# MLP start-up and DMA order: sync queue joins the written-order chain; xmid stores and stream transposes move into the step schedule, and first weight casts move to later steps

A Trainium2 kernel in Tile, reviewed for correctness before it was run.

## The reference

~~~python
import jax, jax.numpy as jnp
from jax import lax
import numpy as np
D_MODEL = 1024
BATCH = 1
SEQ = 512
DEPTH = 2
N_A_LAYERS = DEPTH // 2
N_B_LAYERS = DEPTH - N_A_LAYERS
FOX_HEADS = 16
FOX_HEAD_DIM = D_MODEL // FOX_HEADS
FOX_WIDTH = FOX_HEADS * FOX_HEAD_DIM
FOX_IN_COLS = 3 * FOX_WIDTH + FOX_HEADS
MLA_HEADS = 8
QK_NOPE_DIM = 128
QK_ROPE_DIM = 64
V_HEAD_DIM = 128
Q_LORA_RANK = 384
KV_LORA_RANK = 256
ROPE_BASE = 10000.0
D_FF = 4 * D_MODEL
Q_BLOCK = 128
EPS = 1e-6
kernel_name = "yoco_fox_mla_hybrid"
def rms_norm(x, g):
    xf = x.astype(jnp.float32)
    y = xf * lax.rsqrt(jnp.mean(xf * xf, axis=-1, keepdims=True) + EPS)
    return (y * g.astype(jnp.float32)).astype(x.dtype)
def sq_relu_mlp(h, w_up, w_down):
    return jnp.square(jax.nn.relu(h @ w_up)) @ w_down
def rope_tables(seq_len, dim):
    inv = 1.0 / (ROPE_BASE ** (jnp.arange(0, dim, 2, dtype=jnp.float32) / dim))
    ang = jnp.arange(seq_len, dtype=jnp.float32)[:, None] * inv[None, :]
    return jnp.cos(ang), jnp.sin(ang)
def apply_rope(t, cos, sin):
    cos = cos.astype(t.dtype)
    sin = sin.astype(t.dtype)
    half = t.shape[-1] // 2
    t1, t2 = t[..., :half], t[..., half:]
    return jnp.concatenate([t1 * cos - t2 * sin, t2 * cos + t1 * sin], axis=-1)
def causal_block_attention(logits_fn, q_parts, v):
    B, S = v.shape[0], v.shape[1]
    nb = S // Q_BLOCK
    blocks = tuple(jnp.moveaxis(t.reshape((B, nb, Q_BLOCK) + t.shape[2:]), 1, 0) for t in q_parts)
    kpos = jnp.arange(S)
    def one_block(args):
        i, qb = args
        logits = logits_fn(qb)
        qpos = i * Q_BLOCK + jnp.arange(Q_BLOCK)
        logits = jnp.where(kpos[None, :] <= qpos[:, None], logits, -jnp.inf)
        p = jax.nn.softmax(logits, axis=-1).astype(v.dtype)
        return jnp.einsum('bhqk,bkhd->bqhd', p, v)
    out = lax.map(one_block, (jnp.arange(nb), blocks))
    return jnp.moveaxis(out, 0, 1).reshape((B, S) + out.shape[3:])
def fox_mixer(h, w_in, b_f, w_out):
    B, S, _ = h.shape
    proj = h @ w_in
    q = proj[..., :FOX_WIDTH].reshape(B, S, FOX_HEADS, FOX_HEAD_DIM)
    k = proj[..., FOX_WIDTH:2 * FOX_WIDTH].reshape(B, S, FOX_HEADS, FOX_HEAD_DIM)
    v = proj[..., 2 * FOX_WIDTH:3 * FOX_WIDTH].reshape(B, S, FOX_HEADS, FOX_HEAD_DIM)
    f_logit = proj[..., 3 * FOX_WIDTH:].astype(jnp.float32) + b_f.astype(jnp.float32)
    cum = jnp.cumsum(jax.nn.log_sigmoid(f_logit), axis=1)
    c_keys = jnp.transpose(cum, (0, 2, 1))
    scale = FOX_HEAD_DIM ** -0.5
    def logits_fn(qb):
        q_blk, c_blk = qb
        s = jnp.einsum('bqhd,bkhd->bhqk', q_blk, k, preferred_element_type=jnp.float32) * scale
        return s + jnp.transpose(c_blk, (0, 2, 1))[..., None] - c_keys[:, :, None, :]
    ctx = causal_block_attention(logits_fn, (q, cum), v)
    return ctx.reshape(B, S, FOX_WIDTH) @ w_out
def mla_shared_kv(stream, kv_norm_g, w_kv_a, kv_a_norm_g, w_kv_b, cos, sin):
    B, S, _ = stream.shape
    src = rms_norm(stream, kv_norm_g)
    kv_a = src @ w_kv_a
    c_kv = rms_norm(kv_a[..., :KV_LORA_RANK], kv_a_norm_g)
    k_rope = apply_rope(kv_a[..., KV_LORA_RANK:], cos, sin)
    kv_b = (c_kv @ w_kv_b).reshape(B, S, MLA_HEADS, QK_NOPE_DIM + V_HEAD_DIM)
    k_nope = kv_b[..., :QK_NOPE_DIM]
    v = kv_b[..., QK_NOPE_DIM:]
    return k_nope, k_rope, v
def mla_mixer(h, w_q_a, q_a_norm_g, w_q_b, w_out, k_nope, k_rope, v, cos, sin):
    B, S, _ = h.shape
    c_q = rms_norm(h @ w_q_a, q_a_norm_g)
    q = (c_q @ w_q_b).reshape(B, S, MLA_HEADS, QK_NOPE_DIM + QK_ROPE_DIM)
    q_nope = q[..., :QK_NOPE_DIM]
    q_rope = apply_rope(q[..., QK_NOPE_DIM:], cos[:, None, :], sin[:, None, :])
    scale = (QK_NOPE_DIM + QK_ROPE_DIM) ** -0.5
    def logits_fn(qb):
        qn, qr = qb
        s = jnp.einsum('bqhd,bkhd->bhqk', qn, k_nope, preferred_element_type=jnp.float32)
        s = s + jnp.einsum('bqhr,bkr->bhqk', qr, k_rope, preferred_element_type=jnp.float32)
        return s * scale
    ctx = causal_block_attention(logits_fn, (q_nope, q_rope), v)
    return ctx.reshape(B, S, MLA_HEADS * V_HEAD_DIM) @ w_out
def setup_inputs(seed: int = 0) -> dict:
    key = jax.random.key(seed)
    ks = jax.random.split(key, 24)
    def w(k, shape, fan_in):
        return jax.random.normal(k, shape, jnp.float32) * (fan_in ** -0.5)
    def gain(k, shape):
        return 1.0 + 0.02 * jax.random.normal(k, shape, jnp.float32)
    return {
        "x": jax.random.normal(ks[0], (BATCH, SEQ, D_MODEL), jnp.float32),
        "norm_mix_g": gain(ks[1], (DEPTH, D_MODEL)),
        "norm_ffn_g": gain(ks[2], (DEPTH, D_MODEL)),
        "fox_w_in": w(ks[3], (N_A_LAYERS, D_MODEL, FOX_IN_COLS), D_MODEL),
        "fox_b_f": 1.0 + 0.1 * jax.random.normal(ks[4], (N_A_LAYERS, FOX_HEADS), jnp.float32),
        "fox_w_out": w(ks[5], (N_A_LAYERS, FOX_WIDTH, D_MODEL), FOX_WIDTH),
        "kv_norm_g": gain(ks[6], (D_MODEL,)),
        "mla_w_kv_a": w(ks[7], (D_MODEL, KV_LORA_RANK + QK_ROPE_DIM), D_MODEL),
        "mla_kv_a_norm_g": gain(ks[8], (KV_LORA_RANK,)),
        "mla_w_kv_b": w(ks[9], (KV_LORA_RANK, MLA_HEADS * (QK_NOPE_DIM + V_HEAD_DIM)), KV_LORA_RANK),
        "mla_w_q_a": w(ks[10], (N_B_LAYERS, D_MODEL, Q_LORA_RANK), D_MODEL),
        "mla_q_a_norm_g": gain(ks[11], (N_B_LAYERS, Q_LORA_RANK)),
        "mla_w_q_b": w(ks[12], (N_B_LAYERS, Q_LORA_RANK, MLA_HEADS * (QK_NOPE_DIM + QK_ROPE_DIM)), Q_LORA_RANK),
        "mla_w_out": w(ks[13], (N_B_LAYERS, MLA_HEADS * V_HEAD_DIM, D_MODEL), MLA_HEADS * V_HEAD_DIM),
        "ffn_w_up": w(ks[14], (DEPTH, D_MODEL, D_FF), D_MODEL),
        "ffn_w_down": w(ks[15], (DEPTH, D_FF, D_MODEL), D_FF),
        "final_norm_g": gain(ks[16], (D_MODEL,)),
    }
def reference(x, norm_mix_g, norm_ffn_g, fox_w_in, fox_b_f, fox_w_out, kv_norm_g,
              mla_w_kv_a, mla_kv_a_norm_g, mla_w_kv_b, mla_w_q_a, mla_q_a_norm_g,
              mla_w_q_b, mla_w_out, ffn_w_up, ffn_w_down, final_norm_g):
    S = x.shape[1]
    cos, sin = rope_tables(S, QK_ROPE_DIM)
    k_nope = k_rope = v_shared = None
    for layer in range(DEPTH):
        h = rms_norm(x, norm_mix_g[layer])
        if layer < N_A_LAYERS:
            x = x + fox_mixer(h, fox_w_in[layer], fox_b_f[layer], fox_w_out[layer])
        else:
            b = layer - N_A_LAYERS
            x = x + mla_mixer(h, mla_w_q_a[b], mla_q_a_norm_g[b], mla_w_q_b[b], mla_w_out[b],
                              k_nope, k_rope, v_shared, cos, sin)
        x = x + sq_relu_mlp(rms_norm(x, norm_ffn_g[layer]), ffn_w_up[layer], ffn_w_down[layer])
        if layer == N_A_LAYERS - 1:
            k_nope, k_rope, v_shared = mla_shared_kv(x, kv_norm_g, mla_w_kv_a, mla_kv_a_norm_g,
                                                     mla_w_kv_b, cos, sin)
    return rms_norm(x, final_norm_g)
_drawn_inputs = setup_inputs
def setup_inputs(seed=0):
    import zlib
    import numpy as np
    out = dict(_drawn_inputs(seed))
    spreads = {}
    factors = {'norm_mix_g': 3.684,
     'kv_norm_g': 8.0,
     'mla_kv_a_norm_g': 8.0,
     'mla_q_a_norm_g': 8.0,
     'final_norm_g': 2.848}
    for name, (base, spread) in spreads.items():
        noise = np.random.default_rng([zlib.crc32(name.encode()), seed]).standard_normal(out[name].shape)
        drawn = base * np.exp(spread * noise) if base else spread * noise
        out[name] = __import__('jax').numpy.asarray(drawn.astype(out[name].dtype))
    for name, factor in factors.items():
        out[name] = (out[name] * factor).astype(out[name].dtype)
    return out
~~~

## The kernel before

This version passed the check below.

Parts that the change does not touch are left out, as marked.

~~~python
import math
from contextlib import ExitStack
import numpy as np
import concourse.bass as bass
import concourse.tile as tile
from concourse import mybir
from concourse._compat import with_exitstack
from concourse.masks import make_identity
F32 = mybir.dt.float32
F32R = mybir.dt.float32r
I32 = mybir.dt.int32
AF = mybir.ActivationFunctionType
ALU = mybir.AluOpType
P = 128
D = 1024
S = 512
NB = S // P
KD = D // P
FH = 16
FHD = 64
MH = 8
NOPE = 128
ROPE = 64
KVR = 256
QR = 384
DFF = 4096
EPS = 1e-6
QK_SCALES = (FHD**-0.5, 1.0)
SKEW = 3
FILL1 = (12, 18)
FILL2 = (6, 6)
RP1 = 40
RP2 = 14
RSQRT_BITS = 0x5F3759DF
MASK = -3.0e38
HALF = 512
CHUNKS = 3
PRODUCTS = {
    "q1": ("A11", "B11"),
    "q5": ("S1", "T1"),
    "p6": ("S2", "T2"),
    "x3": ("S4", "B22"),
    "x2": ("A12", "B21"),
    "x4": ("A22", "T4"),
    "p7": ("S3", "T3"),
}
STRAIGHT = {"x2": (0, 0), "x3": (0, 1), "x4": (1, 0)}
PATTERN = "U U q1 U q5 U p6 U x3 U x2 U x4 U p7".split()
CLOSING_PATTERN = "U U q1 U U q5 U p6 U U x3 U x2 p7 x4".split()
V4_BEFORE = (5, 6)
def gain_columns():
    names = [("mix0", 8), ("ffn0", 8), ("kv", 8), ("mix1", 8), ("ffn1", 8), ("kva", 2), ("qa", 3), ("bf", 1)]
    at, out = 0, {}
    for n, w in names:
        out[n] = (at, w)
        at += w
    return out, at
GCOL, NG = gain_columns()
def pieces():
    out = [("f", 128)]
    out += [("qk", 1024)] * 2 + [("v", 1024)] * 4
    for p in range(1, FH // 2):
        out += [("v4", 1024)] * (2 * V4_BEFORE.count(p)) + [("qk", 1024)] * 2
    out += [("fo", 1024)] * 8
    out += [("ffn0", 1024)] * 40
    out += [("ka", 1024)] * 6
    out += [("kvb_v", 1024), ("kvb_n", 1024)] + [("qb_r", 384), ("qb_n", 768)] * 2
    out += [("kvb_n", 1024), ("qb_r", 384), ("qb_n", 768), ("kvb_v", 1024), ("qb_r", 384), ("qb_n", 768)]
# ... lines 69 to 71 left out
PIECES = pieces()
APART = [i for n in ("fo", "mo") for i in [j for j, p in enumerate(PIECES) if p[0] == n][3:5]]
OFFS = np.concatenate([[0], np.cumsum([P * w for _, w in PIECES])]).tolist()
DOWN = OFFS[-1]
@with_exitstack
def trunk(ctx: ExitStack, tc: tile.TileContext, xT, wts, gains, fing, rope, out):
    real = tc.nc
    order = {"on": False, "last": {}}
    class Engine:
        def __init__(self, name):
            self.name, self.engine = name, getattr(real, name)
        def __getattr__(self, op):
            fn = getattr(self.engine, op)
            def call(*args, **kw):
                ins = fn(*args, **kw)
                if order["on"]:
                    before = order["last"].get(self.name)
                    if before is not None:
                        tc.add_manual_dep(
                            ins.ins,
                            before,
                            mybir.DependencyInfo(mybir.DependencyClass.NoSync, mybir.DependencyReason.DATA),
                            reason="as written",
                        )
                    order["last"][self.name] = ins.ins.name
                return ins
            return call
    class Core:
        tensor, vector, scalar = (Engine(n) for n in ("tensor", "vector", "scalar"))
        sync, gpsimd = real.sync, real.gpsimd
    nc = Core()
    const = ctx.enter_context(tc.tile_pool(name="const", bufs=1))
    wpool = ctx.enter_context(tc.tile_pool(name="wpool", bufs=3))
    rp = ctx.enter_context(tc.tile_pool(name="rp", bufs=RP1))
    tp_ = ctx.enter_context(tc.tile_pool(name="tmp", bufs=8))
    small = ctx.enter_context(tc.tile_pool(name="small", bufs=4))
    keep = ctx.enter_context(tc.tile_pool(name="keep", bufs=1, space=bass.MemoryType.DRAM))
    uid = [0]
    psum = {}
    def stage(name, **tags):
        if psum:
            psum["stack"].close()
        psum["stack"] = ExitStack()
        psum["pool"] = psum["stack"].enter_context(
            tc.tile_pool(name=f"ps_{name}", bufs=1, space=bass.MemoryType.PSUM, reuse_waits="tile")
        )
        psum["tags"] = tags
    def nm(s):
        uid[0] += 1
        return f"{s}{uid[0]}"
    def bank(tag, shape=(P, S)):
        return psum["pool"].tile(list(shape), F32, tag=tag, name=nm(tag), bufs=psum["tags"][tag])
    def rt(shape=(P, S)):
        return rp.tile(list(shape), F32R, tag="r", name=nm("r"))
    def tt(shape=(P, S)):
        return tp_.tile(list(shape), F32, tag="t", name=nm("t"))
    def f32(ap):
        return ap.bitcast(F32)
    mm = nc.tensor.matmul
    stage("fox", acc=3, sc=2, tp=3)
    gsb = const.tile([P, NG], F32, name="gsb")
    nc.scalar.dma_start(gsb, gains)
    ident = const.tile([P, P], F32, name="ident")
    make_identity(real, ident)
    ones = const.tile([P, 1], F32, name="ones")
    nc.vector.memset(ones, 1.0)
    warm = const.tile([P, 1], F32, name="warm")
    nc.scalar.copy(warm, ones)
    maskz = const.tile([P, S], F32, name="maskz")
    nc.gpsimd.memset(maskz, 0.0)
    nc.gpsimd.affine_select(
        out=maskz[:, S - P :], in_=maskz[:, S - P :], pattern=[[-1, P]], compare_op=ALU.is_ge, fill=MASK, base=0, channel_multiplier=1
    )
    def g(name, k=0):
        c = GCOL[name][0] + k
        return gsb[:, c : c + 1]
    def split(src, hi=None, lo=None):
        hi = rt() if hi is None else hi
        lo = rt() if lo is None else lo
        nc.scalar.copy(hi, src)
        nc.vector.tensor_tensor(lo, src, f32(hi), op=ALU.subtract)
        return hi, lo
    state = {"next": 0, "ready": {}}
    def emit_piece(n):
        name, w = PIECES[n]
        raw = wpool.tile([P, 1024], F32, tag="raw", name=nm("raw"), bufs=2)
        nc.sync.dma_start(raw[:, :w], wts[OFFS[n] : OFFS[n] + P * w].rearrange("(p w) -> p w", p=P))
        if n in APART:
            his, los = [rt(), rt()], [rt(), rt()]
            for j in range(2):
                split(raw[:, j * S : (j + 1) * S], his[j], los[j])
            state["ready"][n] = [(his[k // 4][:, c], los[k // 4][:, c]) for k in range(KD) for c in [slice(k % 4 * P, k % 4 * P + P)]]
            return
        hi = wpool.tile([P, 1024], F32R, tag="whi", name=nm("whi"))
        lo = wpool.tile([P, 1024], F32R, tag="wlo", name=nm("wlo"))
        if name == "f":
# ... lines 168 to 170 left out
            nc.vector.memset(f32(lo), 0.0)
            nc.scalar.copy(hv[:, :, :FH], rv)
            nc.vector.tensor_tensor(lv[:, :, :FH], rv, f32(hv[:, :, :FH]), op=ALU.subtract)
        else:
# ... lines 175 to 177 left out
    AHEAD = 1
# ... lines 179 to 186 left out
    def three(dst, whi, wlo, xhi, xlo, start, stop, flip=False):
# ... lines 188 to 191 left out
        else:
            mm(dst, whi, xhi, start=start, stop=False)
            mm(dst, whi, xlo, start=False, stop=False)
            mm(dst, wlo, xhi, start=False, stop=stop)
    def blocks(w, nk=KD, at=0):
        if isinstance(w, list):
            return w
        return [tuple(t[:, at + k * P : at + (k + 1) * P] for t in w) for k in range(nk)]
    def linear(dst, w, xs, nk=KD, at=0):
        for k, b in enumerate(blocks(w, nk, at)):
            three(dst, *b, *xs[k], k == 0, k == nk - 1)
    def scaled(x, gname, k):
# ... lines 204 to 206 left out
        return hi, lo
    def square_sum(acc, x, first, sq=None):
        if first:
            nc.scalar.activation(out=acc, in_=x, func=AF.Square)
# ... lines 211 to 220 left out
    def rsqrt_mean(ss, dim, mult=1.0, alone=False):
        nb = ss.shape[-1]
        v, y, a = (small.tile([P, nb], F32, tag=f"rs{j}", name=nm("rs")) for j in range(3))
# ... lines 224 to 244 left out
    def rstd_tile(r, tag="tp"):
        rb = along_tokens(r, tag)
        t = small.tile([P, S], F32, tag="rstd", name=nm("rstd"), bufs=2)
# ... lines 248 to 272 left out
    def soft_step(scs, n, biases):
        m, rs, r = (small.tile([P, 2], F32, tag=f"sm{j}", name=nm("sm"), bufs=4) for j in range(3))
# ... lines 275 to 295 left out
    def attention(pairs, apool, start, scores, values, fill, per_step, out_gen):
        bufs = {}
        def turn(st, e):
            p, i, Ls = st
            if (p, e) not in bufs:
                bufs[p, e] = [apool.tile([P, 13, P], F32R, tag=t, name=nm(t), bufs=3) for t in ("pth", "ptl")]
# ... lines 302 to 337 left out
    with ExitStack() as fx:
        vpool = fx.enter_context(tc.tile_pool(name="fox_v", bufs=12))
        apool = fx.enter_context(tc.tile_pool(name="fox_a", bufs=2))
        dpool = fx.enter_context(tc.tile_pool(name="fox_d", bufs=1, space=bass.MemoryType.DRAM))
# ... lines 342 to 361 left out
        rstd = rstd_tile(r)
        def qk_parts(pp, scale):
            t = tt()
            nc.vector.scalar_tensor_tensor(out=t, in0=pp, scalar=scale, in1=rstd, op0=ALU.mult, op1=ALU.mult)
# ... lines 366 to 375 left out
        def value_parts(q, tb, src):
            vt = vpool.tile([P, 4, 2, FHD], F32R, tag="v", name=nm("v"))
# ... lines 378 to 383 left out
        def forget_sums():
# ... lines 385 to 401 left out
            csc = dpool.tile([FH, S], F32, name="csc")
# ... lines 403 to 433 left out
        def start(p):
            if p:
                fill.until(("qk", p))
            for q in (p, p + 1):
                if q < FH // 2 and q not in nbs:
                    nb = apool.tile([P, 2, S], F32, tag="nb", name=nm("nb"))
                    nc.sync.dma_start(nb, csc[2 * q : 2 * q + 2, :].partition_broadcast(P))
                    nbs[q] = nb
        def scores(p, i):
            n = (i + 1) * P
            q = slice(i * P, n)
            (qh, ql), (kh, kl) = qk[p]
            scs = [bank("sc"), bank("sc")]
            for a, b2, st, sp in ((qh, kh, True, False), (qh, kl, False, False), (ql, kh, False, True)):
                for e in range(2):
# ... lines 449 to 454 left out
        def values(p, e, pth, ptl):
# ... lines 456 to 460 left out
            hd = 2 * p + e
            cx = bank("tp")
            for j in range(NB):
                w = v2[hd // 4, j][:, hd % 4].rearrange("p a d -> p (a d)")
                mm(cx[:, j * P :], w, pth[:, 4 * j : 3 * j + 4, :], start=j == 0, stop=False)
                mm(cx[:, j * P :], w, ptl[:, 4 * j : 3 * j + 4, :], start=False, stop=j == NB - 1)
            own = slice(e * FHD, (e + 1) * FHD)
            oth = slice((1 - e) * FHD, (2 - e) * FHD)
            nc.scalar.copy(cs[own], cx[oth])
            nc.vector.tensor_tensor(cs[own], cs[own], cx[own], op=ALU.add)
            whole[0] += e
        whole = [0]
# ... lines 473 to 486 left out
        def out_gen(tags):
            return out_begin("fo", tags, outs, lambda: whole[0], ctx_part)
        fill.add("out", out_gen(["acc"] * 3))
        fill.run(12)
        attention(FH // 2, apool, start, scores, values, fill, FILL1, out_gen)
        fill.until("out2")
        split_ctx(FH // 2 - 1)
    def out_proj(name, ctxs, res, outs):
        acc = tt()
        for f in range(KD):
            xf = f32(rt())
            nc.sync.dma_start(xf, res[:, f, :])
            if f < len(outs):
                op, w = outs[f]
                three(op, *w[KD - 1], *ctxs[KD - 1], False, True)
            else:
                op = bank("acc")
                linear(op, piece(name), ctxs)
            nc.vector.tensor_tensor(xf, xf, op, op=ALU.add)
            square_sum(acc, xf, f == 0)
            x.append(xf)
        return acc
    x = []
    acc = out_proj("fo", [parts[k] for k in range(KD)], xT, outs)
    def ffn(acc, layer, tokens, tail, begin=None):
        gname = f"ffn{layer}"
        base = DOWN + layer * (2 * CHUNKS) * HALF * D
        first = [n for n, _ in PIECES].index(gname)
        assert state["next"] == first, (state["next"], first)
        with ExitStack() as fs:
            rawp = fs.enter_context(tc.tile_pool(name="mlp_raw", bufs=8, reuse_waits="tile"))
            sp = fs.enter_context(tc.tile_pool(name="mlp_s", bufs=4, reuse_waits="tile"))
            h = [scaled(x[k], gname, k) for k in range(KD)]
            if begin:
                begin()
            s, quads, s1, held, filled = {}, {}, {}, {}, set()
            norm = {}
            seq = [("U", n) for n in range(8)]
            for c in range(CHUNKS):
                n = 8 * (c + 1)
                for what in CLOSING_PATTERN if c == CHUNKS - 1 else PATTERN:
                    if what == "U":
                        seq.append(("U", n))
                        n += 1
                    else:
                        seq += [(what, 2 * c), (what, 2 * c + 1)]
                assert n == 8 * (c + 2)
            due = {}
            def at(step, rank, fn, *args):
                due.setdefault(max(step, -8), []).append((rank, len(due.get(max(step, -8), [])), fn, args))
            posted = {n: m + 1 for m, (what, n) in enumerate(seq) if what == "U"}
            def sub(out, a, b):
                nc.vector.tensor_tensor(out, a, b, op=ALU.subtract)
            whole, los = {}, {}
            def w_cast(m, src, own):
                if own:
                    hi = wpool.tile([P, 1024], F32R, tag="whi", name=nm("whi"))
                    nc.scalar.copy(hi, src())
                    whole[m] = (hi,)
                else:
                    whole[m] = (rt(), rt())
                    for j in range(2):
                        nc.scalar.copy(whole[m][j], src()[:, j * S : (j + 1) * S])
            def w_low(m, src):
                hi = whole[m]
                if len(hi) == 1:
                    lo = wpool.tile([P, 1024], F32R, tag="wlo", name=nm("wlo"))
                    sub(lo, src(), f32(hi[0]))
                    los[m] = [(hi[0][:, j * S : (j + 1) * S], lo[:, j * S : (j + 1) * S]) for j in range(2)]
                else:
                    los[m] = []
                    for j in range(2):
# ... lines 559 to 562 left out
            def load(n):
                raws[n] = wpool.tile([P, 1024], F32, tag="raw", name=nm("raw"), bufs=2)
                nc.sync.dma_start(raws[n], wts[OFFS[n] : OFFS[n] + P * 1024].rearrange("(p w) -> p w", p=P))
            def quad(hf, a, b):
                t = quads[hf, a, b] = rawp.tile([P, 2 * S], F32, tag="q", name=nm("q"))
                o = base + (hf * 4 + a * 2 + b) * P * 2 * S
                nc.sync.dma_start(t, wts[o : o + P * 2 * S].rearrange("(p w) -> p w", p=P))
            def up_mm(m, n):
                up = held["up", n] = bank("up")
                for k in range(KD):
                    hi, lo = (t[:, k % 4 * P : k % 4 * P + P] for t in los[m][k // 4])
                    three(up, hi, lo, *h[k], k == 0, k == KD - 1)
                if n == 0:
                    rs = norm["rs"] = rstd_of(acc, D, tag="go")
                    r2 = norm["r2"] = small.tile([P, NB], F32, tag="r2", name=nm("r2"))
                    nc.gpsimd.tensor_tensor(r2, rs, rs, op=ALU.mult)
                if n == 2 and layer == 0:
                    norm["row"] = rstd_tile(norm["rs"], "go")
            def up_post(n):
                hf, j = divmod(n, HALF // P)
                if j == 0:
                    s[hf] = sp.tile([P, HALF // P, S], F32, tag="s", name=nm("s"))
                dst, up = s[hf][:, j, :], held.pop(("up", n))
                if layer == 0 and hf >= 2 * CHUNKS:
                    nc.vector.scalar_tensor_tensor(out=dst, in0=up, scalar=0.0, in1=norm["row"], op0=ALU.max, op1=ALU.mult)
                else:
                    nc.scalar.activation(out=dst, in_=up, func=AF.Relu)
                nc.scalar.activation(out=dst, in_=dst, func=AF.Square)
            def right(hf, kind):
                q = {f"B{a + 1}{b + 1}": quads.get((hf, a, b)) for a in range(2) for b in range(2)}
                return q["B11" if kind in ("T1", "T2", "T4") else "B12" if kind == "T3" else kind]
            def right_sum(hf, kind):
                b11, b12, b21, b22 = (quads.get((hf, a, b)) for a in range(2) for b in range(2))
# ... lines 596 to 601 left out
            def left_sum(hf, kind):
                a = lefts(hf)
                if kind == "S1":
                    s1[hf] = sp.tile([P, 2, S // 2], F32, tag="s1", name=nm("s1"), bufs=2)
# ... lines 606 to 608 left out
                elif kind == "S4":
                    sub(s1[hf], a["A12"], s1[hf])
                else:
                    sub(a["A21"], a["A11"], a["A21"])
            acts = {}
            def s_cast(m, hf, kind):
                hi = tt([P, 2, S // 2]).bitcast(F32R)
                nc.scalar.copy(hi, left(hf, kind))
                acts[m] = [hi]
            def s_low(m, hf, kind):
# ... lines 619 to 621 left out
            def down_mm(m, to, hf):
                kept = to[0] == "p"
                begin, end = (hf == 0, hf == 2 * CHUNKS - 1) if kept else (hf % 2 == 0, hf % 2 == 1)
                if begin:
                    held[to, "bank"] = [bank("keep" if kept else "go") for _ in range(2)]
                lhi, llo = acts.pop(m)
                for b in range(2):
                    t = slice(b * P, (b + 1) * P)
                    for j in range(2):
                        three(held[to, "bank"][b], *los[m][j], lhi[:, j, t], llo[:, j, t], begin and j == 0, end and j == 1, flip=True)
            def add_to(tb, o, src):
                dst, r = tokens[tb][o], norm["r2"][:, tb : tb + 1]
                if layer == 0 and (tb, o) not in filled:
                    nc.vector.tensor_scalar_mul(dst, src, r)
                    filled.add((tb, o))
                else:
                    nc.vector.scalar_tensor_tensor(out=dst, in0=src, scalar=r, in1=dst, op0=ALU.mult, op1=ALU.add)
            def down_post(to):
                for b in range(2):
                    z = held[to, "bank"][b]
                    if to in STRAIGHT:
                        ta, o = STRAIGHT[to]
                        add_to(2 * ta + b, o, z)
                    elif (to, b) not in held:
                        held[to, b] = f32(rt())
                        nc.scalar.copy(held[to, b], z)
                    else:
                        nc.vector.tensor_tensor(held[to, b], held[to, b], z, op=ALU.add)
            def combine(b, part):
# ... lines 651 to 653 left out
                if part == "u2":
                    u2 = held["u2", b] = tt()
                    add(u2, q1, held["p6", "bank"][b])
                elif part == "u3":
                    u3 = held["u3", b] = tt()
                    add(u3, held["u2", b], held["p7", "bank"][b])
                elif part == "c11":
                    add_to(b, 0, q1)
                elif part == "c21":
                    add_to(2 + b, 0, held["u3", b])
                elif part == "v":
                    add(held["u2", b], held["u2", b], q5)
                elif part == "c12":
                    add_to(b, 1, held["u2", b])
                elif part == "u4":
                    add(held["u3", b], held["u3", b], q5)
                else:
                    add_to(2 + b, 1, held["u3", b])
            for m, (what, n) in enumerate(seq):
                own = m % 2 == 0
                if what == "U":
                    if n == 0:
                        parts_ = state["ready"].pop(first)
                        los[0] = [tuple(t[:, j * S : (j + 1) * S] for t in parts_) for j in range(2)]
                    else:
                        src = lambda i=first + n: raws[i]
                        at(m - 8, 9, load, first + n)
                        at(m - 5, 6, w_cast, m, src, own)
                        at(m - 4, 3, w_low, m, src)
                    at(m, 0, up_mm, m, n)
                    at(m + 1, 1, up_post, n)
                    continue
                lk, rk = PRODUCTS[what]
                ready = max(posted[4 * n + j] for j in range(4))
                for key in {"q1": ["00"], "q5": ["01"], "p6": ["11"], "x2": ["10"]}.get(what, []):
                    at(m - 10, 9, quad, n, int(key[0]), int(key[1]))
                if rk[0] == "T":
                    at(m - 6, 4, right_sum, n, rk)
                if lk[0] == "S":
                    assert ready <= m - 4
                    at(max(m - 6, ready), 4.5, left_sum, n, lk)
                src = lambda n=n, rk=rk: right(n, rk)
                at(m - 5, 6, w_cast, m, src, own)
                at(m - 4, 3, w_low, m, src)
                assert ready <= m - 3
                at(max(m - 4, ready), 5, s_cast, m, n, lk)
                at(max(m - 3, ready + 1), 2, s_low, m, n, lk)
                at(m, 0, down_mm, m, what, n)
                if n % 2 and what[0] != "p":
                    at(m + 1, 1, down_post, what)
            tail(len(seq), max(posted.values()), at, locals())
            for step in sorted(due):
                order["on"] = True
                for _, _, fn, args in sorted(due[step], key=lambda d: d[:2]):
                    fn(*args)
            order["on"] = False
            order["last"].clear()
        state["next"] = first + [n for n, _ in PIECES].count(gname)
    stage("mlp0", up=2, go=2, keep=4)
    xmid = keep.tile([P, KD, S], F32, name="xmid")
    for k in range(KD):
        nc.sync.dma_start(xmid[:, k, :], x[k])
    xkeep = keep.tile([P, KD, S], F32, name="xkeep")
    ytok = [[f32(rt()) for _ in range(2)] for _ in range(NB)]
    xnew, hk, hm = {}, {}, {}
    closing = {}
    def close_feature(f):
        if not closing:
            closing["acc"] = tt()
        hk[f] = scaled(xnew[f], "kv", f)
        square_sum(closing["acc"], xnew[f], f == 0)
        hm[f] = scaled(xnew[f], "mix1", f)
        nc.sync.dma_start(xkeep[:, f, :], xnew[f])
    def by_features(e, after, at, fn):
        s, los, load, w_cast, w_low, first, combine = (fn[n] for n in ("s", "los", "load", "w_cast", "w_low", "first", "combine"))
        sh, sl, dn, turned, lows = {}, {}, {}, {}, []
        raws = fn["raws"]
        def hidden(k):
            return s[2 * CHUNKS + k // 4][:, k % 4, :]
        def cast(k):
            sh[k] = rt()
            nc.scalar.copy(sh[k], hidden(k))
        def low(k):
            if k % 4 == 0:
                lows.append(fn["sp"].tile([P, 4, S], F32R, tag="s", name=nm("sl")))
            sl[k] = lows[-1][:, k % 4, :]
            nc.vector.tensor_tensor(sl[k], hidden(k), f32(sh[k]), op=ALU.subtract)
        def reload(f):
            xnew[f] = f32(rt())
            nc.sync.dma_start(xnew[f], xmid[:, f, :])
        def down_mm(m, f):
            dn[f] = bank(("go", "go", "up", "up")[f % 4])
            for k in range(KD):
                hi, lo = (t[:, k % 4 * P : k % 4 * P + P] for t in los[m][k // 4])
                three(dn[f], hi, lo, sh[k], sl[k], k == 0, k == KD - 1)
        def add_x(f, src):
            nc.vector.tensor_tensor(xnew[f], xnew[f], src[f], op=ALU.add)
        def turn(f):
            turned[f] = bank("keep")
            for tb in range(NB):
                nc.tensor.transpose(turned[f][:, tb * P : (tb + 1) * P], ytok[tb][f // 4][:, (f % 4) * P : (f % 4 + 1) * P], ident)
        for k in range(KD):
            at(after + 1 + k // 2, 5, cast, k)
            at(e - 3 + k // 3, 2.5, low, k)
        for f in range(KD):
            m = e + f
            src = lambda i=first + 32 + f: raws[i]
            at(m - 5, 9, load, first + 32 + f)
            at(m - 2, 6, w_cast, m, src, True)
            at(m - 1, 3, w_low, m, src)
            at(m, 0, down_mm, m, f)
            at(m + 1, 1, add_x, f, dn)
            at(e - 1 + f // 2, 9, reload, f)
            t = e + (2, 2, 3, 3, 4, 4, 5, 5)[f]
            at(t, 0.5, turn, f)
            at(t + 1, 1.5, add_x, f, turned)
            if f < 4:
                at(max(t + 1, m + 1), 4, close_feature, f)
        for j, part in enumerate(("u2", "u3", "c11", "c21", "v", "c12", "u4", "c22")):
            for b in range(2):
                at(e + j // 2, 4, combine, b, part)
    ffn(acc, 0, ytok, by_features)
    for f in range(4, KD):
        close_feature(f)
    acc = closing["acc"]
    stage("mla", acc=3, sc=2, tp=3)
    rpstack = ExitStack()
    rp2 = rpstack.enter_context(tc.tile_pool(name="rp2", bufs=RP2, reuse_waits="tile"))
    def rt2():
        return rp2.tile([P, S], F32R, tag="r2", name=nm("r2"))
    ctxs = []
    with ExitStack() as mx:
        apool = mx.enter_context(tc.tile_pool(name="mla_a", bufs=3))
        cpool = mx.enter_context(tc.tile_pool(name="mla_c", bufs=1))
        cost = cpool.tile([P, S], F32, name="cost")
        sint = cpool.tile([P, S], F32, name="sint")
        nc.sync.dma_start(cost, rope[0])
        nc.sync.dma_start(sint, rope[1])
        def turned(t):
            o = tt()
            for b in range(4):
                nc.scalar.copy(o[b * 32 : (b + 1) * 32], t[(b ^ 1) * 32 : (b ^ 1) * 32 + 32])
            return o
        def roped(t):
            o = turned(t)
            a = tt()
            nc.vector.tensor_tensor(a, t, cost, op=ALU.mult)
# ... lines 801 to 807 left out
        def squares(blks):
            accl = tt()
            for b, t in enumerate(blks):
                square_sum(accl, t, b == 0)
            return accl
        def normed(blks, rs, gname):
            res = []
            for b, t in enumerate(blks):
                nc.vector.scalar_tensor_tensor(out=t, in0=t, scalar=g(gname, b), in1=rs, op0=ALU.mult, op1=ALU.mult)
                res.append(split(t, rt2(), rt2()))
            return res
        six = [bank(t) for t in ("acc", "sc", "sc", "acc", "tp", "tp")]
        srcs = [hk, hk, hk, hm, hm, hm]
        kv_t, q_t = [], []
        for part in range(2):
            for n in range(3):
                w = blocks(piece("ka"))
                for m in range(2):
# ... lines 826 to 842 left out
                    elif q == 4:
                        ckv = normed(kv_t, rstd_tile(rs), "kva")
                        q_t.append(evac(six[4]))
                    else:
                        q_t.append(evac(six[5]))
        q_acc = squares(q_t)
# ... lines 849 to 860 left out
        def kn_gen(half):
            w = piece("kvb_n")
            for hd in range(4):
                kp_ = bank("acc")
                linear(kp_, w, ckv, nk=2, at=hd * 2 * P)
                kn[half * 4 + hd] = split(kp_)
                yield 6
        def q_gen(p):
            qp = bank("acc")
            linear(qp, piece("qb_r"), cq, nk=3)
            qr[p] = roped(qp)
            yield 9
            qw = piece("qb_n")
            for e in range(2):
                qp = bank("acc")
                linear(qp, qw, cq, nk=3, at=e * 3 * P)
                qn[2 * p + e] = split(qp)
                yield 9
        def scores(p, i):
            n = (i + 1) * P
            q = slice(i * P, n)
            scs = [bank("sc"), bank("sc")]
            qrh, qrl = qr[p]
            for e in range(2):
# ... lines 885 to 891 left out
        def values(p, e, pth, ptl):
            hd = 2 * p + e
            cx = bank("tp")
            for j in range(NB):
                c = slice((hd % 4) * P, (hd % 4 + 1) * P)
                wh, wl = (v[:, c] for v in vh[hd // 4, j])
                mv = slice(4 * j, 3 * j + 4)
                three(cx[:, j * P :], wh, wl, pth[:, mv, :], ptl[:, mv, :], j == 0, j == NB - 1)
            ctxs.append(split(cx, rt2(), rt()))
        outs = []
# ... lines 902 to 910 left out
        def out_gen(tags):
            return out_begin("mo", tags, outs, lambda: len(ctxs), lambda k: ctxs[k])
        fill.add("out", out_gen(["acc"] * 3))
        fill.run(6)
        rs = rstd_of(q_acc, QR, scale)
        fill.until("v0")
        cq = normed(q_t, rstd_tile(rs), "qa")
        fill.until("q0")
        attention(MH // 2, apool, lambda p: fill.until(f"q{p}"), scores, values, fill, FILL2, out_gen)
        fill.until("out2")
    x = []
    acc = out_proj("mo", ctxs, xkeep, outs)
    rpstack.close()
    stage("mlp1", up=2, go=2, keep=4)
    xtok = [[f32(rt()) for _ in range(2)] for _ in range(NB)]
    fpool = ctx.enter_context(tc.tile_pool(name="fin", bufs=1, reuse_waits="tile"))
    gfin = fpool.tile([P, D], F32, name="gfin")
    nc.scalar.dma_start(gfin, fing.partition_broadcast(P))
    sums = fpool.tile([P, 2, NB], F32, name="sums")
    def turn_stream():
        for tb in range(NB):
            for o in range(2):
                pp = bank("keep")
                for j in range(4):
                    nc.tensor.transpose(pp[:, j * P : (j + 1) * P], x[4 * o + j][:, tb * P : (tb + 1) * P], ident)
                nc.scalar.copy(xtok[tb][o], pp)
    def half_sum(tb, o):
        junk = tt()
        nc.scalar.activation(out=junk, in_=xtok[tb][o], func=AF.Square, accum_out=sums[:, o, tb : tb + 1])
    def finish(tb):
        half_sum(tb, 0)
        ss = small.tile([P, 1], F32, tag="ss", name=nm("ss"))
        nc.vector.tensor_tensor(ss, sums[:, 0, tb : tb + 1], sums[:, 1, tb : tb + 1], op=ALU.add)
        rs = rsqrt_mean(ss, D, alone=True)
        for oh in range(2):
            t = tt()
            nc.vector.scalar_tensor_tensor(out=t, in0=xtok[tb][oh], scalar=rs, in1=gfin[:, oh * S : (oh + 1) * S], op0=ALU.mult, op1=ALU.mult)
            q = (nc.sync, nc.gpsimd)[oh]
            q.dma_start(out[tb * P : (tb + 1) * P, oh * S : (oh + 1) * S], t)
    def by_tokens(e, after, at, fn):
        s, los, quads, quad, w_cast, w_low, combine, add_to = (fn[n] for n in ("s", "los", "quads", "quad", "w_cast", "w_low", "combine", "add_to"))
        sh, sl, dn, lows = {}, {}, {}, []
        def hidden(k):
            return s[2 * CHUNKS + k // 4][:, k % 4, :]
        def cast(k):
            sh[k] = rt()
            nc.scalar.copy(sh[k], hidden(k))
        def low(k):
            if k % 4 == 0:
                lows.append(fn["sp"].tile([P, 4, S], F32R, tag="s", name=nm("sl")))
            sl[k] = lows[-1][:, k % 4, :]
            nc.vector.tensor_tensor(sl[k], hidden(k), f32(sh[k]), op=ALU.subtract)
        def block_mm(tb, o):
            dn[tb, o] = bank(("go", "go", "up", "up")[tb])
            t = slice(tb * P, (tb + 1) * P)
            for i in range(4):
                for j in range(2):
                    k = i // 2 * 4 + j * 2 + i % 2
                    three(dn[tb, o], *los["w", o, i][j], sh[k][:, t], sl[k][:, t], i == 0 and j == 0, i == 3 and j == 1, flip=True)
        for k in range(KD):
            at(after + 1 + k // 2, 5, cast, k)
            at(e - 3 + k // 3, 2.5, low, k)
        for o in range(2):
            for i in range(4):
                m = ("w", o, i)
                hf, a = 2 * CHUNKS + i // 2, i % 2
                src = lambda hf=hf, a=a, o=o: quads[hf, a, o]
                due = e - 5 + i if o else e - 1 + i
                at(due - 4, 9, quad, hf, a, o)
                at(due, 6, w_cast, m, src, i % 2 == 0 if o else i == 0)
                at(due + 1, 3, w_low, m, src)
        for n, (o, tb) in enumerate((o, tb) for o in (1, 0) for tb in range(NB)):
            at(e + n, 0, block_mm, tb, o)
            at(e + n + 1, 1, lambda tb=tb, o=o: add_to(tb, o, dn[tb, o]))
            if o == 0:
                at(e + n, 4, half_sum, tb, 1)
                at(e + n + 1, 4, finish, tb)
        for j, part in enumerate(("u2", "u3", "c11", "c21", "v", "c12", "u4", "c22")):
            for b in range(2):
                at(e + j // 2, 4, combine, b, part)
    ffn(acc, 1, xtok, by_tokens, turn_stream)
    psum["stack"].close()
    assert state["next"] == len(PIECES)
def _blk(w, cols):
    a = w[:, cols]
# ... lines 996 to 998 left out
def _pack(i):
    W = FH * FHD
# ... lines 1001 to 1012 left out
    parts += [_cols(i["fox_w_out"][0], f * P, P) for f in range(8)]
    def up(layer):
        return [_cols(i["ffn_w_up"][layer], f * P, P) for f in range(DFF // P)]
    def down(layer):
        w = i["ffn_w_down"][layer].reshape(DFF // HALF, 2, 2, P, 2, S)
        return [w[hf, :, a, :, b].transpose(1, 0, 2) for hf in range(DFF // HALF) for a in range(2) for b in range(2)]
# ... lines 1019 to 1061 left out
def kernel(**inputs):
# ... lines 1063 to 1073 left out
    args = [nc.dram_tensor(n, a.shape, mybir.dt.from_np(a.dtype), kind="ExternalInput").ap() for n, a in arrays.items()]
    args.append(nc.dram_tensor("out", (S, D), F32, kind="ExternalOutput").ap())
# ... lines 1076 to 1080 left out
~~~

## The change

The change makes the opening of both MLPs denser. The sync engine joins the engines whose instructions are chained as written, so that weight loads keep their intended priority. The stores of `x` to `xmid` and the layer-1 transposes into `xtok` no longer run ahead of the MLP. They are spread over its first steps through `at`, and a `BEGIN` table delays the first weight casts to just before they are needed.

~~~diff
--- before.py
+++ after.py
@@ -46,8 +46,9 @@
 }
 STRAIGHT = {"x2": (0, 0), "x3": (0, 1), "x4": (1, 0)}
 PATTERN = "U U q1 U q5 U p6 U x3 U x2 U x4 U p7".split()
 CLOSING_PATTERN = "U U q1 U U q5 U p6 U U x3 U x2 p7 x4".split()
+BEGIN = (0, -1, -1, 0, 1, 2, 3, 4, 4, 5)
 V4_BEFORE = (5, 6)
 def gain_columns():
     names = [("mix0", 8), ("ffn0", 8), ("kv", 8), ("mix1", 8), ("ffn1", 8), ("kva", 2), ("qa", 3), ("bf", 1)]
     at, out = 0, {}
@@ -96,10 +97,10 @@
                     order["last"][self.name] = ins.ins.name
                 return ins
             return call
     class Core:
-        tensor, vector, scalar = (Engine(n) for n in ("tensor", "vector", "scalar"))
-        sync, gpsimd = real.sync, real.gpsimd
+        tensor, vector, scalar, sync = (Engine(n) for n in ("tensor", "vector", "scalar", "sync"))
+        gpsimd = real.gpsimd
     nc = Core()
     const = ctx.enter_context(tc.tile_pool(name="const", bufs=1))
     wpool = ctx.enter_context(tc.tile_pool(name="wpool", bufs=3))
     rp = ctx.enter_context(tc.tile_pool(name="rp", bufs=RP1))
@@ -507,19 +508,17 @@
             x.append(xf)
         return acc
     x = []
     acc = out_proj("fo", [parts[k] for k in range(KD)], xT, outs)
-    def ffn(acc, layer, tokens, tail, begin=None):
+    def ffn(acc, layer, tokens, tail, begin):
         gname = f"ffn{layer}"
         base = DOWN + layer * (2 * CHUNKS) * HALF * D
         first = [n for n, _ in PIECES].index(gname)
         assert state["next"] == first, (state["next"], first)
         with ExitStack() as fs:
             rawp = fs.enter_context(tc.tile_pool(name="mlp_raw", bufs=8, reuse_waits="tile"))
             sp = fs.enter_context(tc.tile_pool(name="mlp_s", bufs=4, reuse_waits="tile"))
             h = [scaled(x[k], gname, k) for k in range(KD)]
-            if begin:
-                begin()
             s, quads, s1, held, filled = {}, {}, {}, {}, set()
             norm = {}
             seq = [("U", n) for n in range(8)]
             for c in range(CHUNKS):
@@ -676,11 +675,12 @@
                         parts_ = state["ready"].pop(first)
                         los[0] = [tuple(t[:, j * S : (j + 1) * S] for t in parts_) for j in range(2)]
                     else:
                         src = lambda i=first + n: raws[i]
+                        cast = max(m - 5, min(m - 2, BEGIN[m])) if m < len(BEGIN) else m - 5
                         at(m - 8, 9, load, first + n)
-                        at(m - 5, 6, w_cast, m, src, own)
-                        at(m - 4, 3, w_low, m, src)
+                        at(cast, 6, w_cast, m, src, own)
+                        at(cast + 1, 3, w_low, m, src)
                     at(m, 0, up_mm, m, n)
                     at(m + 1, 1, up_post, n)
                     continue
                 lk, rk = PRODUCTS[what]
@@ -700,8 +700,9 @@
                 at(max(m - 3, ready + 1), 2, s_low, m, n, lk)
                 at(m, 0, down_mm, m, what, n)
                 if n % 2 and what[0] != "p":
                     at(m + 1, 1, down_post, what)
+            begin(at)
             tail(len(seq), max(posted.values()), at, locals())
             for step in sorted(due):
                 order["on"] = True
                 for _, _, fn, args in sorted(due[step], key=lambda d: d[:2]):
@@ -710,10 +711,12 @@
             order["last"].clear()
         state["next"] = first + [n for n, _ in PIECES].count(gname)
     stage("mlp0", up=2, go=2, keep=4)
     xmid = keep.tile([P, KD, S], F32, name="xmid")
-    for k in range(KD):
-        nc.sync.dma_start(xmid[:, k, :], x[k])
+    xold = x
+    def put_away(at):
+        for k in range(KD):
+            at(1 + k // 2, 9.5, lambda k: nc.sync.dma_start(xmid[:, k, :], xold[k]), k)
     xkeep = keep.tile([P, KD, S], F32, name="xkeep")
     ytok = [[f32(rt()) for _ in range(2)] for _ in range(NB)]
     xnew, hk, hm = {}, {}, {}
     closing = {}
@@ -771,9 +774,9 @@
                 at(max(t + 1, m + 1), 4, close_feature, f)
         for j, part in enumerate(("u2", "u3", "c11", "c21", "v", "c12", "u4", "c22")):
             for b in range(2):
                 at(e + j // 2, 4, combine, b, part)
-    ffn(acc, 0, ytok, by_features)
+    ffn(acc, 0, ytok, by_features, put_away)
     for f in range(4, KD):
         close_feature(f)
     acc = closing["acc"]
     stage("mla", acc=3, sc=2, tp=3)
@@ -926,15 +929,17 @@
     fpool = ctx.enter_context(tc.tile_pool(name="fin", bufs=1, reuse_waits="tile"))
     gfin = fpool.tile([P, D], F32, name="gfin")
     nc.scalar.dma_start(gfin, fing.partition_broadcast(P))
     sums = fpool.tile([P, 2, NB], F32, name="sums")
-    def turn_stream():
-        for tb in range(NB):
-            for o in range(2):
-                pp = bank("keep")
-                for j in range(4):
-                    nc.tensor.transpose(pp[:, j * P : (j + 1) * P], x[4 * o + j][:, tb * P : (tb + 1) * P], ident)
-                nc.scalar.copy(xtok[tb][o], pp)
+    def turn_stream(at):
+        turned = {}
+        def turn(tb, o):
+            turned[tb, o] = bank("keep")
+            for j in range(4):
+                nc.tensor.transpose(turned[tb, o][:, j * P : (j + 1) * P], x[4 * o + j][:, tb * P : (tb + 1) * P], ident)
+        for n, (o, tb) in enumerate((o, tb) for o in range(2) for tb in range(NB)):
+            at(1 + n, 0.5, turn, tb, o)
+            at(2 + n, 1.5, lambda tb, o: nc.scalar.copy(xtok[tb][o], turned[tb, o]), tb, o)
     def half_sum(tb, o):
         junk = tt()
         nc.scalar.activation(out=junk, in_=xtok[tb][o], func=AF.Square, accum_out=sums[:, o, tb : tb + 1])
     def finish(tb):
~~~

## The check

The check is the build for the chip, then a run in the instruction-level simulator with its race detector on. The run must end, and the outputs must be finite and agree with the reference within bounds. The ways it can end:

A. it passes
B. a data race: two accesses to the same memory (SBUF, PSUM or DRAM) that nothing orders, a PSUM bank conflict among them
C. a semaphore race: a wait that different increments can meet, or an increment or clear that is not ordered with a wait and can change what the wait sees
D. deadlock or hang: instructions wait on each other for ever, whether the build finds the cycle, the simulator stops, or the run times out
E. NaN or inf turns up in an output or on the way
F. wrong values: finite, but they differ from the reference by more than the check allows
G. a read of memory that was never written or still holds another tile's data, or an access out of bounds
H. the build refuses the kernel: no space, an operand or instruction that the hardware rules do not allow, or a check of the builder such as low-precision accumulation
I. the chip stops the program with an error

## The review, before the run

**Layer-1 transposes.** `turn` runs at steps 1..8 and its copy at 2..9. `turned` needs at most two of the four `keep` banks at a time. `p6` first takes `keep` banks at step 16, and the first `add_to` into `xtok` comes at step 21. Both follow the copies, so this is safe.

**rp slots (40).** In layer 1 around step 8 there are 4 `x`, 7 `xtok`, 16 `h` and about 10 weight tiles, which makes 37. In layer 0 `x` lives a few steps longer: 8 + 16 + at most 12 is 36. Both fit.

**Casts.** `max(m - 5, min(m - 2, BEGIN[m]))` gives -1, -1, 0, 1, 2, 3, 4, 4, 5 for m = 1..9. The low half follows one step later, always before `up_mm` at m. The `whi`/`wlo` rotation of three holds.

**xmid.** Stores and reloads are both on sync. The Trainium skill ("DMA: Bandwidth & Descriptors") says one queue does not order a read after a write. `xmid` is a tracked DRAM tile, though, and a NoSync edge joins only neighbouring DMAs. No neighbouring pair carries this dependency. The closures bind `xold`, `k`, `tb` and `o` correctly.

**Sync chain at the start.** `raw` has two slots, so each load waits for the `w_low` of the load two before it. L9 (written at step 1) waits for low(7) at step 5, and L12 (step 4) waits for low(8) at step 5. Behind them stand quads and `xmid` stores. Tag `q` is first written only by sync and the stores take no slot, so nothing before step 5 needs them. Steady-state loads come after the lows they wait for. The quad rotation of eight also frees its slots before they are needed.

**Sync chain in `by_features`.** This is the place that deserves the least trust. Load f is written at e+f-5, but it needs low(f-2) at e+f-3, so the load is blocked for two steps. While sync was unchained, reloads could pass it; now they cannot.

At step e+2, rank 9, registration order gives reload(6), load(7), reload(7). Within the iteration `at(m - 5, 9, load, first + 32 + f)` precedes `at(e - 1 + f // 2, 9, reload, f)`. The dependencies are then:

- load(7) needs the `raw` slot of load(5). That slot is freed by cast(5) at e+3, rank 6, and low(5) at e+4, rank 3.
- reload(7) is behind load(7) in the sync chain and makes the first write of `xnew[7] = f32(rt())`, tag `r`.
- `close_feature` 0 and 1 run at `max(t + 1, m + 1)` = e+3, rank 4. `scaled(xnew[f], "kv", f)` yields a hi/lo pair that outlives the MLP. Its body is left out, but those tiles must be `rt()`, tag `r`, written by scalar and vector.
- Tiles of one tag are first written in code order, so these writes must follow reload(7).
- cast(5) and low(5) stand after those writes in the scalar and vector chains.

The cycle is therefore reload(7) → load(7) → low(5) → `close_feature(0)` → reload(7). Free slots do not help, because 26 to 36 of 40 are in use and the block is order rather than space. Before the change the first link did not exist.

The earlier blocked loads close no cycle. Loads 3 to 6 hold back only reloads and the next load, and no other engine makes a first write of tag `r` between each of them and the low that it waits for.

**Other suspicions.** `along_tokens` and `rstd_of` are not shown. They take a PSUM tag and look like PE work; a sync DMA inside them would add a second cycle. The arithmetic is unchanged, so wrong values or NaN are unlikely. A pass remains possible if the scheduler does not hold first writes of `r` strictly in order when slots are free.

Chances: A 0.31, B 0.02, C 0.01, D 0.60, E 0.01, F 0.02, G 0.01, H 0.02, I 0.00

Forecast: D

## The result

The version deadlocked.

~~~text
DeadlockException: Deadlock detected!
Tile raw1150_5336 (needed by I-5337, InstDMACopy from kernel.py::87) is waiting for a slot of tag 'raw' of pool 'wpool' (bufs=2); all of that tag's slots are held by raw1137_5248, raw1143_5288.
If the tiles on a line above must be live at the same time, raise bufs= for their tag or give some of them another tag.
  line 1081, in kernel: with tile.TileContext(nc) as tc:
~~~

## The repair

A later version passed the same check. Against the failing version:

~~~diff
--- before.py
+++ after.py
@@ -71,27 +71,27 @@
     out += [("ffn1", 1024)] * 32
     return out
 PIECES = pieces()
 APART = [i for n in ("fo", "mo") for i in [j for j, p in enumerate(PIECES) if p[0] == n][3:5]]
 OFFS = np.concatenate([[0], np.cumsum([P * w for _, w in PIECES])]).tolist()
 DOWN = OFFS[-1]
 @with_exitstack
 def trunk(ctx: ExitStack, tc: tile.TileContext, xT, wts, gains, fing, rope, out):
     real = tc.nc
-    order = {"on": False, "last": {}}
+    order = {"on": False, "loads": False, "last": {}}
     class Engine:
         def __init__(self, name):
             self.name, self.engine = name, getattr(real, name)
         def __getattr__(self, op):
             fn = getattr(self.engine, op)
             def call(*args, **kw):
                 ins = fn(*args, **kw)
-                if order["on"]:
+                if order["on"] and (self.name != "sync" or order["loads"]):
                     before = order["last"].get(self.name)
                     if before is not None:
                         tc.add_manual_dep(
                             ins.ins,
                             before,
                             mybir.DependencyInfo(mybir.DependencyClass.NoSync, mybir.DependencyReason.DATA),
                             reason="as written",
                         )
                     order["last"][self.name] = ins.ins.name
@@ -698,19 +698,19 @@
                 assert ready <= m - 3
                 at(max(m - 4, ready), 5, s_cast, m, n, lk)
                 at(max(m - 3, ready + 1), 2, s_low, m, n, lk)
                 at(m, 0, down_mm, m, what, n)
                 if n % 2 and what[0] != "p":
                     at(m + 1, 1, down_post, what)
             begin(at)
             tail(len(seq), max(posted.values()), at, locals())
             for step in sorted(due):
-                order["on"] = True
+                order["on"], order["loads"] = True, step < 9
                 for _, _, fn, args in sorted(due[step], key=lambda d: d[:2]):
                     fn(*args)
             order["on"] = False
             order["last"].clear()
         state["next"] = first + [n for n, _ in PIECES].count(gname)
     stage("mlp0", up=2, go=2, keep=4)
     xmid = keep.tile([P, KD, S], F32, name="xmid")
     xold = x
     def put_away(at):
~~~

## Which parts matter

Each of these was run through the same check:

- only the part of the repair at lines 80 to 80 (from `order = {"on": False, "last": {}}`) of the failing version: deadlocked, as before
- only the part of the repair at lines 707 to 707 (from `order["on"] = True`) of the failing version: deadlocked, as before
- the repair without its part at lines 80 to 80 (from `order = {"on": False, "last": {}}`) of the failing version: passed the check
- the repair without its part at lines 88 to 88 (from `if order["on"]:`) of the failing version: deadlocked, as before
- the repair without its part at lines 707 to 707 (from `order["on"] = True`) of the failing version: passed the check

## Why

**Which tiles the message names.** `seq` has 8 + 3 × 22 = 74 entries, so `e` is 74 in `by_features`. The write `at(m - 5, 9, load, first + 32 + f)` puts load(5), load(6) and load(7) at steps 74, 75 and 76. Counting `nm` calls identifies them.

- From load(5) to load(6): one `go` bank, one `wlo`, one `whi`, two `r` tiles for reload(4) and reload(5), and `raw`. That is 6, which takes raw1137 to raw1143.
- From load(6) to load(7): one `up` bank, two `keep` banks for turn(0) and turn(1), one `wlo`, one `whi`, one `r` for reload(6), and `raw`. That is 7, which gives raw1150.

The second number in each name agrees when tiles and instructions are counted together. Step 75 adds 40 (5248 to 5288) and step 76 adds 48 (5288 to 5336). So the waiter is load(7) of layer 0, and the holders are load(5) and load(6), both written before it.

**The cycle.** In code order:

1. Step 76, rank 9: reload(6), load(7), reload(7).
2. Step 77, rank 4: `close_feature` 0 and 1.
3. Step 77, rank 6: cast(5).
4. Step 78, rank 3: low(5), the last reader of raw1137.

`raw` has `bufs=2`, so load(7) cannot start before low(5). The new `sync` member of `Core` chains reload(7) behind load(7). reload(7) is the first write of `xnew[f] = f32(rt())`, tag `r`.

`close_feature` makes further `r` tiles through `scaled`, whose body is left out. First writes of one tag follow code order, so these wait for reload(7). low(5) stands behind `close_feature` in the vector chain. The circle is load(7) → low(5) → `close_feature(0)` → reload(7) → load(7).

The message has no line for tag `r`, which fits a block by order rather than by a lack of `r` slots.

load(6) is not caught the same way. It needs low(4), written at step 77, rank 3, just before `close_feature` at rank 4. In the earlier version sync was not chained, so reload(7) could pass the blocked load.

**The repair.** The condition `if order["on"] and (self.name != "sync" or order["loads"]):` is what matters. The repair without it deadlocks, and the lone parts at lines 80 and 707 deadlock too.

Dropping line 707's part passes: `order["loads"]` then stays False and sync is never chained. Dropping line 80's part passes too: line 707 sets the key before the condition reads it. Each of the two only supplies the flag. The condition with neither would find no such key (not run).

With the whole repair, sync is chained only for `step < 9`, so the edge from load(7) to reload(7) does not exist. That breaks the circle, so it is a cure and not a silenced check. Tile still tracks the data dependencies of the DMAs.

The `BEGIN` table, `put_away` and the new `turn_stream` stay in the passing version and are not the cause.

**Not settled.** The body of `scaled` is not visible, so the `r` tiles in `close_feature` are inferred. Whether layer 1 would also deadlock under a full sync chain was not reached. Writing reload(7) ahead of load(7) at step 76 should also break this circle (not run).

## On a chip

The build stops with the deadlock, so no program reaches a chip. The link from `close_feature` to reload(7) comes from the builder's slot order and not from the data, so nothing shown says that a chip with hand-placed memory would hang in this order.

## The review in hindsight

The review forecast D and named the circle that the evidence supports. The deciding step was writing out the rank-9 order at step e+2, "reload(6), load(7), reload(7)", from the registration order of `at`. It then noticed that reload(7) is a first write of tag `r` which `close_feature` must follow, while low(5) comes later still.

Its claim that "The earlier blocked loads close no cycle" also fits: the waiter in the message counts out as load(7). Its reading that the start-up chain is safe agrees with the repaired version, which keeps sync chained for steps below 9 and passes.

The remaining doubt, 0.31 on a pass, rested on whether first writes of a tag are held in order when slots are free. The result agrees with that ordering.

## What to carry to other kernels

When another engine is added to a chain of instructions in written order, list that queue's instructions step by step. For each one that waits for a slot, find the last reader that frees it. If that reader is written later, check every instruction queued behind the blocked one: if one of them makes the first write of a tile of some tag, and another engine's first write of a tile of that tag comes later in code order and stands ahead of that reader in the reader's own chain, the circle closes. Free slots in that tag do not help, because first writes of a tag keep code order. A chain needed only for a start-up phase can be limited to that phase, as the passing repair does.
